# A change to a kernel

A Trainium2 kernel in raw Bass. Each change is traced through the code before it is run; then its result is given, and at the end why.

## The inputs

From the reference program:

~~~python
D_MODEL = 1024
BATCH = 1
SEQ = 256
DEPTH = 1
N_MIXERS = 2
ATT_HEADS = 8
ATT_HEAD_DIM = D_MODEL // ATT_HEADS
MOBA_BLOCK = 256
MOBA_TOPK = 3
MOBA_QUERY_CHUNK = 32
MLSTM_HEADS = 8
MLSTM_DV = D_MODEL // MLSTM_HEADS
MLSTM_DQK = MLSTM_DV // 2
MLSTM_CHUNK = 64
GATE_SOFTCAP = 15.0
D_FF = 4 * D_MODEL
RMS_EPS = 1e-6
N_ATTN_LAYERS = (DEPTH + N_MIXERS - 1) // N_MIXERS
N_MLSTM_LAYERS = DEPTH // N_MIXERS
DEPTH_2 = 2
CHUNK = 64
Q_BLOCK = 128
HEAD_DIM = 64
CONV_WIDTH = D_MODEL // 2
LRU_WIDTH = D_MODEL // 2
CONV_GROUPS = CONV_WIDTH // HEAD_DIM
LRU_HEADS = LRU_WIDTH // HEAD_DIM
SHORT_CONV_K = 3
LRU_CONV_K = 4
RG_C = 8.0
SB_HEADS = D_MODEL // HEAD_DIM
D_FF_2 = ((8 * D_MODEL // 3 + 255) // 256) * 256
N_MOD = 6
EPS = 1e-6
_drawn_inputs = setup_inputs
def setup_inputs(seed=0):
    out = dict(first_inputs(seed))
    for name, value in second_inputs(seed + 1).items():
        if name != "x":
            out[name + "_2"] = value
    return out
def setup_inputs(seed=0):
    import zlib
    import numpy as np
    out = dict(_drawn_inputs(seed))
    spreads = {}
    factors = {'l0_ada_b_2': 2.716,
     'l0_mix_norm_2': 8.0,
     'l0_conv_b_b_2': 64.0,
     'l0_rg_a_w_2': 3.487,
     'l0_rg_a_b_2': 64.0,
     'l0_rg_x_b_2': 64.0,
     'l0_ffn_norm_2': 64.0,
     'l1_ada_b_2': 4.141,
     'l1_mix_norm_2': 64.0,
     'l1_q_norm_2': 64.0,
     'l1_k_norm_2': 64.0,
     'l1_ffn_norm_2': 64.0,
     'l1_w_qkv_2': 2.669,
     'l1_w_out_2': 2.672}
    for name, (base, spread) in spreads.items():
        noise = np.random.default_rng([zlib.crc32(name.encode()), seed]).standard_normal(out[name].shape)
        drawn = base * np.exp(spread * noise) if base else spread * noise
        out[name] = __import__('jax').numpy.asarray(drawn.astype(out[name].dtype))
    for name, factor in factors.items():
        out[name] = (out[name] * factor).astype(out[name].dtype)
    return out
~~~

## The kernel

This version passes the check below. Parts that the changes do not touch are left out, as marked.

~~~python
from contextlib import ExitStack
import concourse.bass as bass
from concourse import mybir
F32 = mybir.dt.float32
F32R = mybir.dt.float32r
ALU = mybir.AluOpType
ACT = mybir.ActivationFunctionType
AX = mybir.AxisListType
P = 128
TOK = 256
NT = TOK // P
D = 1024
KB = D // P
CH = 512
HALF = 256
UNIT = 2048
# ... lines 17 to 33 left out
U_QKV1 = 0
U_WO1 = U_QKV1 + 12
U_MLP = U_WO1 + 4
U_WIN = U_MLP + 4 * NJ_MLP
U_WOUT0 = U_WIN + 10
U_SG0 = U_WOUT0 + 4
U_QKV2 = U_SG0 + 3 * NJ_SG
U_WOUT1 = U_QKV2 + 12
U_SG1 = U_WOUT1 + 4
U_END = U_SG1 + 3 * NJ_SG
R_CONV_A, R_CONV_B, R_CONV_BIAS, R_RG_A, R_RG_X, R_LAMBDA, N_ROWS = 0, 3, 7, 8, 9, 10, 11
def steps(text):
    return [(s[0], int(s[1:])) for s in text.split()]
ATT_STEPS = steps("""L1 U0 H2 L2 U1 H3 E0 L3 U2 H4 T0 L4 U3 H5 L5 E1 X0 G0 G1 U4 H6 L6 Y0 U5 H7 E2 S0 L7 G2 G3 G4 U6 H8 A0 S1 L8
    U7 H9 E3 L9 W0 A1 S2 U8 H10 W1 G5 L10 A2 S3 G6 U9 H11 E4 W2 L11 A3 S4 G7 U10 H12 W3 G8 L12 A4 S5 G9
    U11 E5 A5 W4 S6 V0 V1 V2 V3 S7 W5 H13 L13 A6 A7 G10 G11 U12 W6 W7 V4 V5 V6 V7 H14 L14 G12 U13 H15 J30 G13 J31 G14
    G15 U14 H16 L16 U15""")
STICK_STEPS = steps("""H4 L4 H5 L5 Q0 R0 N0 H6 L6 H7 L7 P4 H8 L8 P5 T0 B0 H9 L9 P6 H10 L10 P7 Q1 R1 N1 H11 L11 P8 H12 L12
    P9 T1 B1 H13 L13 P10 H14 L14 P11 Q2 R2 N2 H15 L15 P12 H16 L16 P13 T2 B2 H17 L17 P14 H18 L18 P15 Q3 R3 N3 H19
# ... lines 53 to 59 stand in the diff
ADA_ORDER = tuple(range(12)), (0, 1, 2, 3, 4, 5, 8, 9, 6, 7, 10, 11)
QKV_CHUNKS = (0, 2, 1, 3, 4, 5)
WIN_CHUNKS = (4, 3, 1, 2, 0)
OUT_LO_FIRST = ((0, 0), (1, 0), (0, 1), (1, 1))
OUT_HI_FIRST = ((0, 1), (1, 1), (0, 0), (1, 0))
def plus(base, i, per):
    return base if i is None else i * per + base
def block_program(nc, a, out):
    ctx = ExitStack()
    with ctx:
        def sb(name, shape, dt=F32):
            return ctx.enter_context(nc.sbuf_tensor(name, shape, dt))
        def ps(name, shape):
            return ctx.enter_context(nc.psum_tensor(name, shape, F32))
        def sem(name):
            return ctx.enter_context(nc.semaphore(name))
        w_raw = sb("w_raw", [P, SLOTS, PART])
        w_hi = sb("w_hi", [P, SLOTS, PART], F32R)
        w_lo = sb("w_lo", [P, SLOTS, PART], F32R)
# ... lines 79 to 84 left out
        aT_hi, aT_lo = aT[:, 0, :, :], aT[:, 1, :, :]
        hT_hi = sb("hT_hi", [P, 4, TOK], F32R)
# ... lines 87 to 98 left out
        sums = sb("sums", [P, 2])
# ... lines 100 to 118 left out
        SH_M, G_M, GATE_M, SH_F, G_F, GATE_F = (mod[:, c * D:(c + 1) * D] for c in range(6))
# ... lines 120 to 156 left out
        last_h = aT_hi[:, 0:4, :], aT_lo[:, 0:4, :]
# ... lines 158 to 163 left out
        def out_pairs(n):
# ... lines 165 to 167 left out
            return ub[:, n - 2, :].rearrange("p (b n) -> p b n", n=TOK), aT_hi[:, b, :], aT_lo[:, b, :]
        def sum_bank(m):
            if m in (18, 19):
                return acc[:, 2 + m % 2, :]
            if m < 8:
                return (tp[:, 1, :] if m < 4 else acc[:, 1, :], ub[:, 0, :], ub[:, 1, :], acc[:, 2, :])[m % 4]
            return (tp if m < 12 else ub)[:, m % 2, :]
        def flat(h):
            return h.rearrange("p b n -> p (b n)")
        apart = {2 * u + 1: tuple(flat(part) for part in pair) for u, pair in (
            (U_WO1 + 2, (hT_hi[:, :, :], hT_lo[:, :, :])),
            (U_WIN - 2, (aT_hi[:, 4:KB, :], aT_lo[:, 4:KB, :])),
            (U_WOUT0 + 2, (aT_hi[:, 4:KB, :], aT_lo[:, 4:KB, :])),
            (U_QKV2 - 1, (aT_hi[:, 4:KB, :], aT_lo[:, 4:KB, :])),
            (U_WOUT1 + 2, (aT_hi[:, 0:4, :], aT_lo[:, 0:4, :])))}
        before_in_slot = {v + SLOTS: v - SLOTS for v in apart}
        before_in_slot.update({2 * U_QKV2 + 1: 2 * U_QKV2 - 5, 2 * U_QKV2 + 3: 2 * U_QKV2 - 3})
        def slot_of(v):
            return (v + 2 * (v % 2) * (v > 2 * U_QKV2)) % SLOTS
        def rounded_part(v):
            return apart[v][0] if v in apart else w_hi[:, slot_of(v), :]
# ... lines 189 to 194 stand in the diff
            return banks.rearrange("p a (b n) -> p a b n", n=TOK)
        def blocks_of(banks):
            return banks.rearrange("p a (b n) -> p b a n", n=TOK)
        NORMS_T = 3, 5
        def norm_banks(k, t):
            if k in NORMS_T:
                return [acc[:, 2 * t, :], acc[:, 2 * t + 1, :]]
            if k == 1:
                return [acc[:, 0, :], acc[:, 1, :]]
            if k == 2:
                return [tp[:, 0, :], tp[:, 1, :]]
            return [ub[:, 0, :], ub[:, 1, :]] if t else [tp[:, 0, :], tp[:, 1, :]]
        x_loaded = [sem("x_loaded0"), sem("x_loaded1")]
        rows_loaded = sem("rows_loaded")
        small_loaded = sem("small_loaded")
        gain_spread = sem("gain_spread")
        gain_loaded = [sem(f"gain_loaded{n}") for n in range(8)]
        w_loaded = [sem(f"w_loaded{n}") for n in range(SLOTS)]
        hi_done = sem("hi_done")
        lo_done = sem("lo_done")
        w_used = sem("w_used")
# ... lines 216 to 223 left out
        ada_used = sem("ada_used")
        ada_sum = sem("ada_sum")
        ada_out = sem("ada_out")
        ada_hi = sem("ada_hi")
        ada_lo = sem("ada_lo")
# ... lines 229 to 328 left out
        def parts_to(u, i=None, per=0):
            return plus(2 * u, i, 2 * per)
# ... lines 331 to 334 left out
        def _(sp):
# ... lines 336 to 361 left out
            def load_ada(slot, rb, cols_of, before=None, i=None, per=0):
                if before is not None:
                    sp.wait_ge(ada_used, plus(before, i, per))
# ... lines 365 to 476 left out
            project_out(U_WOUT1, w_out1, OUT_LO_FIRST)
# ... lines 478 to 485 left out
        def _(pool):
# ... lines 487 to 497 left out
            def row_rstd(tiles=(0, 1)):
                for t in tiles:
                    n_rstd[0] += 1
                    pool.wait_ge(sq_done, n_rstd[0])
                    chained(pool.tensor_scalar(var[:, t:t + 1], sums[:, t:t + 1], 1.0 / D, EPS, ALU.mult, ALU.add))
# ... lines 503 to 525 left out
            for lo, n, q0 in ((0, P, 0), (P, TOK, P)):
                part = neg_dist[:, lo:lo + n]
                pool.affine_select(out=part, in_=part, compare_op=ALU.is_ge, fill=NEG, base=q0,
                                   pattern=[[-1, n]], channel_multiplier=1).then_inc(consts, 1)
            for step, n in ATT_STEPS:
                if step == "E" and n < 3:
                    start_sums(0, n)
            pool.wait_ge(o_ready, HEADS)
            pool.wait_ge(mix_used, 11)
            start_sums(1, 0, mod_next)
            half_var(0, 0)
            half_var(1, 0)
            half_var(0, 0)
            half_var(1, 0)
            half_var(0, 0)
            half_var(0, 0)
            half_var(1, 1)
            half_var(1, 0)
            row_rstd()
# ... lines 545 to 550 stand in the diff
            for last in (P - 1, SC - 1, SC + P - 1):
                pool.memset(stick_new[:, last:last + 1], 1.0).then_inc(new_sticks, 1)
            row_rstd()
            for q in range(2):
                c = slice(q * HALF, (q + 1) * HALF)
                pool.wait_ge(last_gated, q + 1)
                pool.tensor_tensor(x[:, 1, c], x[:, 1, c], xn[:, 1, c], ALU.add).then_inc(last_added, 1)
        @block.scalar
        def _(act):
            n_chain = [0]
            def chained(ins):
                n_chain[0] += 1
                ins.then_inc(act_chain, 1)
                act.wait_ge(act_chain, n_chain[0])
            def split_hi(u, i=None, per=0):
                if u >= U_END:
                    return
                for v in range(2 * u, 2 * u + 2):
                    split_part(v, i, per)
# ... lines 570 to 580 left out
            def row_square(t, src):
                n_sq[0] += 1
                act.activation(squares[:, t, :], src, ACT.Square, accum_out=sums[:, t:t + 1]).then_inc(sq_done, 1)
# ... lines 584 to 609 left out
            def norm_hi(k, t):
                for g in range(2):
                    act.wait_ge(nT_done, 4 * k + 2 * t + g + 1)
                    act.activation(aT_hi[:, 4 * g:4 * g + 4, t * P:(t + 1) * P],
                                   norm_banks(k, t)[g].rearrange("p (b n) -> p b n", n=P), ACT.Copy).then_inc(n_hi, 1)
            def ada_parts(layer, n0, n1):
                for n in range(n0, n1):
# ... lines 617 to 621 left out
                    act.activation(dst, sum_bank(12 * layer + n), ACT.Copy).then_inc(ada_out, 1)
            def copy_chunk(u, bank, ct):
                act.wait_ge(w_used, parts_to(u + 2))
# ... lines 625 to 627 left out
            def copy_features(u, bank, dst, b):
                act.wait_ge(w_used, parts_to(u + 2))
# ... lines 630 to 634 left out
            def copy_v(u, n):
                act.wait_ge(w_used, parts_to(u + 2))
                act.activation(vtok[:, 0, n * CH:(n + 1) * CH], acc[:, 2 * n, :], ACT.Copy).then_inc(v_a, 1)
            act.dma_start(gain[0:1, 0, :], gains[0].rearrange("(a n) -> a n", a=1)).then_inc(gain_loaded[0], 16)
            def first_norm(u):
# ... lines 640 to 642 left out
                for t in range(NT):
# ... lines 644 to 646 left out
                    chained(act.activation(log_var[:, t:t + 1], sums[:, t:t + 1], ACT.Ln, scale=1.0 / D, bias=eps[:, 0:1]))
# ... lines 648 to 652 left out
            def rounded(dst, src):
                act.activation(dst[0], src, ACT.Copy).then_inc(ada_hi, 1)
            for step, n in ATT_STEPS:
# ... lines 656 to 683 left out
                elif step == "V":
                    act.wait_ge(o_ready, n + 1)
                    act.activation(aT_hi[:, n, :], o_bank[n][:, 0:TOK], ACT.Copy).then_inc(o_hi, 1)
            def mlp_norm(u):
# ... lines 688 to 693 left out
                act.wait_ge(w_used, parts_to(u - 1))
# ... lines 695 to 714 left out
            def mlp_first(u):
                ada_parts(0, 2, 4)
                split_hi(u + 2)
                act.wait_ge(w_used, parts_to(u + 2))
# ... lines 719 to 723 left out
            def mlp_slice(u, j, i=None):
                split_hi(u + 2, i, 8)
                act.wait_ge(w_used, parts_to(u + 1, i, 8))
# ... lines 727 to 729 left out
                act.wait_ge(w_used, parts_to(u + 2, i, 8))
# ... lines 731 to 744 left out
                act.wait_ge(w_used, parts_to(u + 4, i, 8))
# ... lines 746 to 754 left out
            def win_norm(u):
# ... lines 756 to 766 left out
                act.wait_ge(w_used, parts_to(u))
# ... lines 768 to 783 left out
            for step, n in LRU_STEPS:
                if step == "H":
                    split_hi(U_WIN + n)
                elif step == "B":
                    if n == 6:
                        act.wait_ge(ada_used, 22)
# ... lines 790 to 793 left out
                elif step == "X":
                    if n == 0:
                        act.wait_ge(ada_used, 22)
                    else:
                        act.wait_ge(ada_sum, 10)
                    rounded(hT_sums, (G_F, GATE_F)[n])
                elif step == "W":
                    ada_parts(0, 10, 12)
                elif step == "E" and n == 1:
                    act.wait_ge(w_used, parts_to(U_WIN + 4))
# ... lines 804 to 809 left out
                elif step == "E":
                    act.wait_ge(w_used, parts_to(U_WIN + 2 * n + 2))
# ... lines 812 to 847 left out
                elif step == "Z" and n == 0:
                    act.wait_ge(lru_ya, 1)
                    act.activation(aT_hi[:, 0:LB, :], conv_a, ACT.Copy).then_inc(y_hi, 1)
            norm(U_SG0, 1, (0, 0, 2, 4))
            def swiglu(layer):
# ... lines 853 to 856 left out
                def first():
                    split_hi(u + 2)
                    act.wait_ge(w_used, parts_to(u + 2))
# ... lines 860 to 864 left out
                def one(v, j, i=None):
# ... lines 866 to 868 left out
                    act.wait_ge(w_used, parts_to(v + 1, i, 6))
                    act.wait_ge(act_h, plus(j0 + j, i, 2))
                    act.activation(sg_gate, ub[:, :, TOK:], ACT.Copy).then_inc(g_rest, 1)
                    split_part(2 * v + 5, i, 6)
                    act.wait_ge(g_sum, plus(g0 + j, i, 2))
                    act.wait_ge(h_ready, plus(j0 + j, i, 2))
                    act.activation(sg_silu, sg_gate, ACT.Silu).then_inc(act_h, 1)
                    split_part(2 * v + 6, i, 6)
                    act.wait_ge(w_used, parts_to(v + 2, i, 6))
                    act.activation(sg_up, tp[:, :, TOK:], ACT.Copy).then_inc(u_rest, 1)
                    split_part(2 * v + 7, i, 6)
                    hi(j, i)
                    if i is None and j == NJ_SG - 1:
                        return
                    split_part(2 * v + 8, i, 6)
                first()
                one(u + 2, 1)
                with act.Fori(0, (NJ_SG - 3) // 2) as i:
                    for q in range(2):
                        one(u + 5 + 3 * q, 2 + q, i)
# ... lines 889 to 894 stand in the diff
            for step, n in STICK_STEPS:
                if step == "H":
                    split_part(2 * U_QKV2 + n)
                elif step == "Q":
                    act.wait_ge(w_used, parts_to(U_QKV2 + 2 * n + 2))
                    if n >= 1:
                        act.wait_ge(qk_ss_done, n)
                    act.activation(qk_sq, acc[:, 2 * (n % 2):2 * (n % 2) + 2, :].rearrange("p t (h d) -> p (t h) d", d=SB_DH),
                                   ACT.Square).then_inc(qk_sq_done, 1)
                elif step == "N":
                    act.wait_ge(qk_ss_done, n + 1)
                    chained(act.activation(qk_rstd[:, :], qk_ss[:, :], ACT.Ln, scale=1.0 / SB_DH, bias=eps[:, 0:1]))
                    act.activation(qk_rstd[:, :], qk_rstd[:, :], ACT.Exp, scale=-0.5).then_inc(qk_rstd_done, 1)
                    if n == 3:
                        act.preload_act_table_set("sigmoid_and_others")
                elif step == "E":
                    copy_v(U_QKV2 + 2 * n, n - 4)
                elif step == "B":
                    copy_T(qkT, T0["qkv2"] + n, 4 * QKV_CHUNKS[n], qk_gain[:, n % 2:n % 2 + 1])
                elif step == "G":
                    act.wait_ge(z_masked, n + 1)
                    if n >= 1:
                        act.wait_ge(z_left, n)
                    z = ub[:, :, 0:SC]
                    act.activation(stick_keep.rearrange("p (h n) -> p h n", h=2), z, ACT.Sigmoid,
                                   scale=-SB_DH ** -0.5).then_inc(z_keep, 1)
                    if n >= 2:
                        act.wait_ge(wT_ready, n - 1)
                    act.activation(stick_w[:, n % 2, :].rearrange("p (h n) -> p h n", h=2), z, ACT.Sigmoid,
                                   scale=SB_DH ** -0.5).then_inc(z_beta, 1)
                elif step == "C":
                    act.wait_ge(wT_ready, n + 1)
                    act.activation(stick_wT[:, 2 * n:2 * n + 2, :], tp[:, :, 0:SC], ACT.Copy).then_inc(wT_copied, 1)
                elif step == "O":
# ... lines 929 to 934 stand in the diff
        def _(dve):
            n_chain = [0]
            def chained(ins):
                n_chain[0] += 1
                ins.then_inc(dve_chain, 1)
                dve.wait_ge(dve_chain, n_chain[0])
            def split_lo(u, i=None, per=0):
                if u >= U_END:
                    return
                for v in range(2 * u, 2 * u + 2):
                    split_part(v, i, per)
            def split_part(v, i=None, per=0):
                dve.wait_ge(hi_done, hi_count(v, i, per))
                dve.tensor_tensor(rest_part(v), w_raw[:, v % SLOTS, :], rounded_part(v).bitcast(F32),
                                  ALU.subtract).then_inc(lo_done, 1)
            def splits(u0, u1):
                for u in range(u0, u1):
                    split_lo(u)
            def bank_lo(dst, hi, bank):
                return dve.tensor_tensor(dst, bank, hi.bitcast(F32), ALU.subtract)
# ... lines 955 to 957 left out
            def norm_rows(t, g, shift, out=0):
# ... lines 959 to 961 left out
                for g in range(2):
                    if out:
                        dve.wait_ge(ada_out, out + g + 1)
# ... lines 965 to 967 left out
            def norm_lo(t, q):
                k = n_norm[0]
                n_norm[0] += t * q
                dve.wait_ge(n_hi, 4 * k + 2 * t + q + 1)
                part = (slice(None), slice(4 * q, 4 * q + 4), slice(t * P, (t + 1) * P))
                bank_lo(aT_lo[part], aT_hi[part], norm_banks(k, t)[q].rearrange("p (b n) -> p b n", n=P)).then_inc(n_lo, 1)
# ... lines 974 to 983 left out
            def mlp_norm(u, g_post, g):
# ... lines 985 to 995 left out
                dve.wait_ge(w_used, parts_to(u))
# ... lines 997 to 1004 left out
                norm_lo(0, 0)
                norm_lo(0, 1)
# ... lines 1007 to 1010 left out
                norm_lo(1, 0)
                norm_lo(1, 1)
            def win_norm(u, g_post, g, shift):
# ... lines 1014 to 1034 left out
                norm_lo(0, 0)
                residual(1)
                norm_lo(0, 1)
# ... lines 1038 to 1040 left out
                norm_lo(1, 0)
                norm_lo(1, 1)
# ... lines 1043 to 1045 left out
            def gate(t, g, n=None):
                part = columns(n)
                chained(dve.tensor_tensor(xn[:, t, part], acc_tile(t)[:, part], g[:, part], ALU.mult))
            def add_gated(t, n=None):
                part = columns(n)
                return dve.tensor_tensor(x[:, t, part], x[:, t, part], xn[:, t, part], ALU.add)
            def gated(t, g, n=None):
# ... lines 1053 to 1061 left out
            def gated_out(n, u_end, g_mod):
                dve.wait_ge(w_used, parts_to(u_end - 1))
                chained(gated(1, g_mod, 1))
                dve.wait_ge(half_done, n)
                gated(0, g_mod, 0).then_inc(x_ready, 1)
                dve.wait_ge(tile0_done, n + 1)
                gated(0, g_mod, 1).then_inc(x_ready, 1)
# ... lines 1069 to 1074 left out
                dve.wait_ge(w_used, parts_to(u_end))
                chained(gated_quarter(3, g_mod))
                added_quarter(3).then_inc(x_ready, 1)
            def gated_norm(n, u_end, g_mod, g, shift):
                dve.wait_ge(half_done, n)
                gated(0, g_mod, 0)
                dve.wait_ge(tile0_done, n + 1)
                gated(0, g_mod, 1).then_inc(x_ready, 1)
# ... lines 1083 to 1087 left out
                dve.wait_ge(w_used, parts_to(u_end))
# ... lines 1089 to 1093 left out
                norm_lo(0, 0)
                norm_lo(0, 1)
                norm_rows(1, g, shift)
                split_part(2 * u_end + 2)
                norm_lo(1, 0)
                norm_lo(1, 1)
                split_part(2 * u_end + 3)
            def gated_norm_halves(n, u_end, g_mod, g, shift, out):
                split_part(2 * u_end)
                dve.wait_ge(tile0_first, n // 2 + 1)
                gated(0, g_mod, 0)
                if out:
                    split_part(2 * u_end + 1)
                dve.wait_ge(tile0_done, n + 1)
                gated(0, g_mod, 1).then_inc(x_ready, 1)
                dve.wait_ge(x_ready, 2 * n + 1)
                norm_scale(0, g)
                dve.wait_ge(w_used, parts_to(u_end - 1))
                gated(1, g_mod, 0)
                norm_rows(0, g, shift, out)
                if not out:
# ... lines 1115 to 1124 stand in the diff
                split_part(2 * u_end + 3)
                norm_lo(1, 1)
            def ada(slot, loads, third, col, before, i=None, per=0, step=0, src=None, dst=None):
                dve.wait_ge(ada_loaded[slot], plus(16 * loads, i, 16 * step))
                if before:
                    dve.wait_ge(ada_used, plus(before, i, per))
                part = mod[:, third * UNIT:(third + 1) * UNIT] if dst is None else dst
                dve.scalar_tensor_tensor(part, ada_slot[slot] if src is None else src, silu_c[:, bass.ds(col, 1)], part,
                                         ALU.mult, ALU.add).then_inc(ada_used, 1)
            def ada_mix(n):
                if n == 0:
                    dve.wait_ge(cols_done, 2)
                    dve.wait_ge(ada_bias, 16 * 3)
                dve.wait_ge(mix_loaded[n % 6], 16 * (n // 6 + 1))
                if n >= 2:
                    dve.wait_ge(mix_used, n - 1)
                part = mod[:, n % 2 * D:(n % 2 + 1) * D]
                dve.scalar_tensor_tensor(part, mix_slot[n % 6], silu_c[:, n // 2:n // 2 + 1], part,
                                         ALU.mult, ALU.add).then_inc(mix_used, 1)
            n_rests = [0]
            def rounded_rest(dst, src):
                n_rests[0] += 1
                dve.wait_ge(ada_hi, n_rests[0])
                dve.tensor_tensor(dst[1], src, dst[0].bitcast(F32), ALU.subtract).then_inc(ada_lo, 1)
            def ada_gain(layer, c, out):
                dve.wait_ge(ada_out, out)
                g = 4 + 2 * layer + (c == 4)
                dve.wait_ge(gain_loaded[g], 16)
                part = mod[:, c * D:(c + 1) * D]
                dve.scalar_tensor_tensor(part, part, 1.0, gain[:, g % 4, :], ALU.add, ALU.mult).then_inc(ada_gain_done, 1)
            def copy_chunk(u, bank, ct):
                dve.wait_ge(w_used, parts_to(u + 2))
# ... lines 1157 to 1159 left out
            def copy_features(u, bank, dst, b):
                dve.wait_ge(w_used, parts_to(u + 2))
# ... lines 1162 to 1166 left out
            def copy_v(u, n):
                dve.wait_ge(w_used, parts_to(u + 2))
                dve.tensor_copy(vtok[:, 1, n * CH:(n + 1) * CH], acc[:, 2 * n + 1, :]).then_inc(v_v, 1)
            for t in range(NT):
# ... lines 1171 to 1178 left out
                norm_lo(t, 0)
                norm_lo(t, 1)
# ... lines 1181 to 1213 left out
            for step, n in ATT_STEPS:
# ... lines 1215 to 1236 left out
                elif step == "V":
                    dve.wait_ge(o_hi, n + 1)
                    bank_lo(aT_lo[:, n, :], aT_hi[:, n, :], o_bank[n][:, 0:TOK]).then_inc(o_lo, 1)
# ... lines 1240 to 1258 left out
            def mlp_sum(j, h, i=None):
                part = gbuf[:, 2 * h:2 * h + 2, :]
                dve.wait_ge(m_rest, plus(2 * j + h - 1, i, 4))
                dve.tensor_tensor(part, part, (ub, tp)[h][:, :, 0:TOK], ALU.add).then_inc(m_sum, 1)
# ... lines 1263 to 1323 left out
            for step, n in LRU_STEPS:
# ... lines 1325 to 1334 left out
                elif step == "X":
                    rounded_rest(hT_sums, (G_F, GATE_F)[n])
                elif step == "F":
                    for m in (8, 9):
                        dve.wait_ge(ada_sum, m + 1)
                        dve.tensor_copy(mod[:, m * CH:(m + 1) * CH], sum_bank(m)).then_inc(ada_out, 1)
                elif step == "I":
                    dve.wait_ge(ada_out, 10)
# ... lines 1343 to 1355 left out
                elif step == "K":
# ... lines 1357 to 1372 left out
                elif step == "R":
                    dve.wait_ge(lru_yb, 1)
                    dve.wait_ge(y_hi, 1)
                    dve.tensor_tensor(hT_lo[:, :, :], lru_h, hT_hi[:, :, :].bitcast(F32),
                                      ALU.subtract).then_inc(y_lo, 1)
# ... lines 1378 to 1381 left out
                elif step == "Z":
                    dve.wait_ge(y_hi, 2)
                    dve.tensor_tensor(aT_lo[:, 0:LB, :], conv_a, aT_hi[:, 0:LB, :].bitcast(F32),
                                      ALU.subtract).then_inc(y_lo, 1)
            dve.wait_ge(ada_gain_done, 2)
            gated_norm_halves(2, U_SG0, GATE_M, G_F, SH_F, 0)
            def swiglu(layer):
# ... lines 1389 to 1414 left out
                    split_part(2 * v + 6, i, 6)
                    dve.wait_ge(u_rest, plus(g0 + j, i, 2))
                    dve.tensor_tensor(sg_up, sg_up, tp[:, :, 0:TOK], ALU.add).then_inc(u_sum, 1)
                    dve.wait_ge(u_sum, plus(g0 + j, i, 2))
                    dve.wait_ge(act_h, plus(j0 + j + 1, i, 2))
                    dve.tensor_tensor(sg_h, sg_silu, sg_up, ALU.mult).then_inc(h_ready, 1)
                    split_part(2 * v + 7, i, 6)
                    hidden_lo(j, i)
                    if i is None and j == NJ_SG - 1:
                        return
                    split_part(2 * v + 8, i, 6)
                first()
                one(u + 2, 1)
                if layer == 0:
                    ada_gain(1, 1, 16)
                    dve.wait_ge(ada_bias, 96)
                with dve.Fori(0, (NJ_SG - 3) // 2) as i:
                    for q in range(2):
                        one(u + 5 + 3 * q, 2 + q, i, kb=q if layer == 0 else None)
# ... lines 1434 to 1439 stand in the diff
            dve.wait_ge(small_loaded, 16 * 8)
            def qk_norm(c):
                src = acc[:, 2 * (c % 2):2 * (c % 2) + 2, :].rearrange("p t (h d) -> p (t h) d", d=SB_DH)
                dst = tokbuf[:, (T0["qkv2"] + c) % 2, :, :].rearrange("p t (h d) -> p (t h) d", d=SB_DH)
                dve.wait_ge(qk_rstd_done, c + 1)
                if c >= 2:
                    dve.wait_ge(cT1, T0["qkv2"] + c - 1)
                dve.tensor_tensor(dst, src, qk_rstd[:, :].unsqueeze(2).broadcast_to([P, 16, SB_DH]),
                                  ALU.mult).then_inc(chunk_v, 1)
            def stick_mask(p):
                dve.wait_ge(z_ready, p + 1)
                diag = ub[:, :, :].rearrange("p a (b n) -> p (a b) n", n=TOK)[:, :, 0:P]
                dve.tensor_tensor(diag, diag, sb_mask[:, :].unsqueeze(1).broadcast_to([P, 4, P]), ALU.add).then_inc(z_masked, 1)
            def stick_left_of(p):
                n = 2 * SC - 1
                if p >= 1:
                    dve.wait_ge(z_w, p)
                dve.wait_ge(z_keep, p + 1)
# ... lines 1458 to 1466 left out
            for step, n in STICK_STEPS:
                if step == "L":
                    split_part(2 * U_QKV2 + n)
                elif step == "R":
                    dve.wait_ge(qk_sq_done, n + 1)
                    dve.reduce_sum(qk_ss[:, :], qk_sq, AX.X).then_inc(qk_ss_done, 1)
                elif step == "E":
                    copy_v(U_QKV2 + 2 * n, n - 4)
                elif step == "N":
                    qk_norm(n)
                elif step == "B":
                    copy_T(qkT, T0["qkv2"] + n, 4 * QKV_CHUNKS[n], qk_gain[:, n % 2:n % 2 + 1])
                elif step == "M":
                    stick_mask(n)
                elif step == "A":
                    stick_left_of(n)
                elif step == "D":
                    stick_weights(n)
                elif step == "O":
# ... lines 1486 to 1491 stand in the diff
            dve.wait_ge(ada_out, 24)
            gated_out(5, U_END, gate_ffn)
        @block.tensor
        def _(pe):
            def part_ready(v, i=None, per=0):
                pe.wait_ge(lo_done, plus(v + 1, i, 2 * per))
            def project_tile(v, t, k, outp, op_hi, op_lo, start, stop):
                wh, wl, q = rounded_part(v), rest_part(v), slice(t * P, (t + 1) * P)
                for n in range(2):
                    c = slice(n * CH, (n + 1) * CH)
                    pe.matmul(outp, op_hi[:, k + n, q], wh[:, c], start=start and n == 0, stop=False)
                    pe.matmul(outp, op_hi[:, k + n, q], wl[:, c], start=False, stop=False)
                    last = pe.matmul(outp, op_lo[:, k + n, q], wh[:, c], start=False, stop=stop and n == 1)
                return last
            def project(u, h, bank, i=None, per=0, first=0, operand=None, lo_count=0, parts=(0, 1)):
                op_hi, op_lo = operand or (aT_hi[:, 4 * h:4 * h + 4, :], aT_lo[:, 4 * h:4 * h + 4, :])
                if lo_count:
                    for q in range(2):
# ... lines 1510 to 1615 left out
            def project_T(u, h, banks, i=None, per=0):
                for q in range(2):
                    v = 2 * u + q
                    part_ready(v, i, per)
                    for f in range(2):
                        outp = banks[f][:, h * TOK:(h + 1) * TOK]
                        for k in range(4):
                            c, b = slice(k * HALF + f * P, k * HALF + (f + 1) * P), 4 * q + k
                            wh, wl = rounded_part(v)[:, c], rest_part(v)[:, c]
                            pe.matmul(outp, wh, aT_hi[:, b, :], start=b == 0, stop=False)
                            pe.matmul(outp, wh, aT_lo[:, b, :], start=False, stop=False)
                            last = pe.matmul(outp, wl, aT_hi[:, b, :], start=False, stop=b == KB - 1)
                    last.then_inc(w_used, 1)
            def project_T_wide(u, banks, i=None, per=0):
                for q in range(2):
                    v = 2 * u + q
                    part_ready(v, i, per)
                    for f in range(2):
                        for k in range(4):
                            c, b = slice(k * HALF + f * P, k * HALF + (f + 1) * P), 4 * q + k
                            pe.matmul(banks[f], rounded_part(v)[:, c], aT[:, :, b, :], start=b == 0, stop=False)
                            last = pe.matmul(banks[f][:, 0:TOK], rest_part(v)[:, c], aT_hi[:, b, :], start=False,
                                             stop=b == KB - 1)
                    last.then_inc(w_used, 1)
            def entry(u, banks, behind_T0, before_T1, gated=False, ada_parts=0, tile1_out=0):
                k = n_norm[0]
                n_norm[0] += 1
                def products(t, p, op, w, begin=False, end=False):
                    v, blocks = 2 * u + p, 4 if gated else 2
                    part = w(v)
                    for n in range(blocks):
                        b = 4 * (p % 2) + n if gated else 2 * p + n
                        out = banks[t][:, HALF * (p // 2):HALF * (p // 2 + 1)] if gated else banks[t]
                        width = HALF if gated else CH
                        last = pe.matmul(out, op[:, b, t * P:(t + 1) * P], part[:, n * width:(n + 1) * width],
                                         start=begin and n == 0, stop=end and n == blocks - 1)
                    return last
                def half(t, p):
                    pe.wait_ge(n_hi, 4 * k + 2 * t + 1 + (p % 2 if gated else p // 2))
                norm_T(k, 0)
                behind_T0()
                for t in range(NT):
                    hi, lo = rounded_part, rest_part
                    order = ((0, hi), (0, lo), (1, hi), (1, lo), (2, hi), (3, hi)) if gated else (
                        (0, hi), (1, hi), (0, lo), (1, lo), (2, hi), (3, hi))
                    if t == 1 and tile1_out:
                        pe.wait_ge(ada_out, tile1_out)
                    for p, w in order:
# ... lines 1664 to 1668 left out
                        products(t, p, aT_hi, w, p == 0 and w is hi)
                    if t == 0:
                        for p in range(4):
                            if p == 2:
                                if ada_parts:
                                    pe.wait_ge(ada_out, ada_parts)
                                before_T1()
                                norm_T(k, 1)
                            pe.wait_ge(n_lo, 4 * k + 1 + (p % 2 if gated else p // 2))
                            products(0, p, aT_lo, rounded_part)
                    elif not gated:
                        pe.wait_ge(n_lo, 4 * k + 3)
                        for p in range(2):
                            products(1, p, aT_lo, rounded_part).then_inc(w_used, 1)
                    else:
                        for p in range(2):
                            pe.wait_ge(n_lo, 4 * k + 3 + p)
                            products(1, p, aT_lo, rounded_part).then_inc(w_used, 1)
                pe.wait_ge(n_lo, 4 * k + 4)
                for p in range(2, 4):
                    part_ready(2 * u + p)
                    products(0, p, aT_hi, rest_part, end=p == 3)
                    products(1, p, aT_hi, rest_part)
                    products(1, p, aT_lo, rounded_part, end=p == 3).then_inc(w_used, 1)
# ... lines 1693 to 1705 left out
            def out_last(u, order, lo_count=0, sums=()):
                v, h = 2 * u + 4, order[2][1]
                op_hi, op_lo = aT_hi[:, 4 * h:4 * h + 4, :], aT_lo[:, 4 * h:4 * h + 4, :]
# ... lines 1709 to 1736 left out
                if sums:
                    ada_sums(1, *sums)
# ... lines 1739 to 1757 left out
            entry(U_QKV1, (acc[:, 0, :], acc[:, 1, :]), no_sums, no_sums)
# ... lines 1759 to 1770 left out
            for step, n in ATT_STEPS:
# ... lines 1772 to 1800 left out
                    pe.wait_ge(cT_v, C0["qkv1"] + (4 if n >= HEADS // 2 else 2))
                    if n >= 2:
                        pe.wait_ge(s_max, n - 1)
                    scores(n, qkT[:, n, :], qkT[:, HEADS + n, :]).then_inc(s_ready, 1)
                elif step == "W":
                    pe.wait_ge(s_norm, 2 * n + 2)
                    pe.wait_ge(cT_a, C0["qkv1"] + chunks)
                    pe.wait_ge(cT_v, C0["qkv1"] + chunks)
                    if n >= 2:
                        pe.wait_ge(pT_copied, n - 1)
                    weights_T(n, prob[:, n % 4, :]).then_inc(pT_ready, 1)
                    weights = n + 1
                elif step == "V":
                    pe.wait_ge(v_a, 2)
                    pe.wait_ge(v_v, 2)
                    pe.wait_ge(pT_copied, HEADS if n >= 6 else n + 1)
                    if n >= 4:
                        pe.wait_ge(s_max, HEADS)
                    f = slice(n * DH, (n + 1) * DH)
# ... lines 1820 to 1836 stand in the diff
                    if m >= 8 and m not in (18, 19):
                        pe.wait_ge(ada_out, m - 1)
                    of = mod_next if layer and c < 4 else mod
                    pe.matmul(sum_bank(m), ones[:, :], of[:, c * CH:(c + 1) * CH], start=True,
                              stop=True).then_inc(ada_sum, 1)
            pe.wait_ge(consts, 2)
            pe.wait_ge(mix_used, 16)
            ada_sums(0, 0, 2)
            entry(U_MLP, tp_banks, lambda: ada_sums(0, 2, 3), lambda: ada_sums(0, 3, 4), tile1_out=1)
            pe.wait_ge(ada_out, 4)
            def mlp_slice(j, i=None):
                u = U_MLP + 4 * j - 2
                if j > 1:
                    pe.wait_ge(m_sum, plus(2 * j - 3, i, 4))
                project_T_wide(u, ub_banks, i, 8)
                if j > 1:
                    pe.wait_ge(m_sum, plus(2 * j - 2, i, 4))
                else:
                    pe.wait_ge(h_ready, 1)
                    hidden_T(htok, acc)
                project_T_wide(u + 1, tp_banks, i, 8)
# ... lines 1858 to 1869 left out
            pe.wait_ge(ada_used, 22)
            pe.wait_ge(post_scaled, 3)
            ada_sums(0, 4, 6)
            entry(U_WIN, (acc[:, 0, :], acc[:, 1, :]), lambda: ada_sums(0, 6, 7), lambda: ada_sums(0, 7, 8), tile1_out=5)
            for step, n in LRU_STEPS:
                if step == "U" and 1 < n < 10:
                    c = n // 2
                    if n == 2:
                        pe.wait_ge(ada_out, 8)
# ... lines 1879 to 1891 left out
                    if n < 12:
                        out_unit(U_WOUT0, OUT_HI_FIRST, n - 10, (hT_hi, hT_lo), lo_count=1 - n % 2)
                    elif n == 12:
                        out_last(U_WOUT0, OUT_HI_FIRST, 2)
                elif step == "S":
                    if n == 1:
                        pe.wait_ge(ada_out, 10)
                    rounded_sums(8 + 2 * n, hT_halves(), n + 1)
                elif step == "T":
                    pe.wait_ge(chunk_a, T0["win"] + 1)
                    pe.wait_ge(chunk_v, T0["win"] + 1)
                    chunk_T(T0["win"], C0["win"])
                elif step == "G":
                    pe.wait_ge(small_loaded, 16 * 8)
                    pe.wait_ge(lru_xr, 1)
                    if n == 1:
                        pe.wait_ge(lru_r, 1)
                    for b in range(LB):
                        last = pe.matmul(ub[:, b // 2, (b % 2) * TOK:(b % 2 + 1) * TOK], rg_w[:, n, b, :],
# ... lines 1911 to 1923 stand in the diff
                    if j > 1:
                        pe.wait_ge(g_sum, plus(g0 + j - 1, i, 2))
                    project_T_wide(v, ub_banks, i, 6)
                    if j > 1:
                        pe.wait_ge(u_sum, plus(g0 + j - 1, i, 2))
                    else:
                        pe.wait_ge(h_ready, j0 + 1)
                        hidden_T(sg_h, acc)
                    project_T_wide(v + 1, tp_banks, i, 6)
                    pe.wait_ge(hT_lo_done, plus(j0 + j, i, 2))
                    down(v + 2, (j - 1) % 2, i, 6, first=j == 1, left=last_left if i is None and j == NJ_SG - 1 else (),
                         close=close)
                one(1)
                with pe.Fori(0, (NJ_SG - 3) // 2) as i:
                    for q in range(2):
                        one(2 + q, i)
                one(NJ_SG - 1, close=layer == 1)
                if layer:
                    pe.wait_ge(g_sum, g0 + NJ_SG - 1)
# ... lines 1943 to 1950 stand in the diff
            def third_sum():
                pe.wait_ge(tile1_gated, 1)
                ada_sums(1, 6, 7)
            entry(U_QKV2, (acc[:, 0, :], acc[:, 1, :]), third_sum, last_sum, ada_parts=18)
            def pair_scores(p):
                for q, k, lo in ((slice(0, P), slice(0, P), 0), (slice(P, TOK), slice(0, TOK), P)):
                    for e in range(2):
                        f = slice(SB_DH * e, SB_DH * (e + 1))
                        last = pe.matmul(ub[:, e, lo:lo + k.stop], qkT[f, p, q], qkT[f, KB + p, k], start=True, stop=True)
                return last
            def pair_weighted(p):
                out = pair_out(p)
                for v, q, w in ((0, slice(0, TOK), slice(0, TOK)), (1, slice(P, TOK), slice(TOK, SC))):
                    for e in range(2):
                        f = slice(SB_DH * e, SB_DH * (e + 1))
                        last = pe.matmul(out[f, q], vtok[:, v, p * P + SB_DH * e:p * P + SB_DH * (e + 1)],
                                         stick_wT[:, 2 * p + e, w], start=v == 0, stop=v == 1)
                return last
            for step, n in STICK_STEPS:
                if step == "P" and n < 24:
                    c = n // 4
                    if n == 4:
                        pe.wait_ge(ada_out, 20)
# ... lines 1974 to 1977 left out
                elif step == "P":
# ... lines 1979 to 1983 left out
                    if n < 28:
                        out_unit(U_WOUT1, OUT_LO_FIRST, n // 2 - 12, (hT_hi, hT_lo), parts=(n % 2,))
                    elif n == 28:
                        out_last(U_WOUT1, OUT_LO_FIRST, sums=(8, 10))
# ... lines 1988 to 2034 left out
~~~

## The check

Each version is built for the chip and then run in the instruction-level simulator with its race detector on. The run must end, and the outputs must be finite and agree with the reference within bounds. A version can fail by a data race, a semaphore race, a deadlock, NaN or inf, wrong values, a read of memory that it has not written, or a refusal by the build. The simulator fills memory that was never written with NaN and refuses most reads of bytes that still belong to an earlier tile.

## Change 1, to the kernel above

~~~diff
--- before.py
+++ after.py
@@ -53,7 +53,7 @@
     P16 S0 M0 L19 G0 H20 A0 P17 T3 S1 M1 H21 D0 L20 G1 A1 P18 W0 S2 M2 D1 B3 H22 C0 G2 L21 A2
     P19 W1 S3 M3 D2 H23 C1 G3 L22 A3 P20 W2 S4 M4 D3 H24 C2 E4 G4 L23 A4 P21 W3 S5 V0 V1 M5 D4 H25 C3 G5 L24 A5 O0
     P22 W4 S6 V2 V3 M6 D5 H26 C4 G6 L25 A6 O1 P23 W5 S7 E5 M7 D6 H27 C5 G7 L26 A7 D7 P24 W6 H28 L27 C6
-    P25 W7 L28 V4 V5 C7 O2 H29 L29 P26 V6 V7 O3 H30 L30 P27 H31 L31 P28 H32 P29 H33 P30""")
+    P25 W7 L28 V4 V5 C7 O2 H29 L29 P26 V6 V7 O3 H30 L30 P27 H31 L31 P28 K0 H32 P29 H33 P30""")
 LRU_STEPS = steps("""B6 U0 H2 L2 U1 H3 E0 L3 M6 U2 H4 T0 L4 C0 B7 U3 H5 E1 L5 U4 H6 G0 L6 M7 X0 U5 H7 S0 F0 X1 G1 D0 E2
     L7 U6 S1 H8 L8 D1 U7 H9 L9 Q0 E3 P0 U8 H10 W1 Y0 L10 R0 J0 U9 H11 E4 L11 K0 U10 H12 Z0 L12 Z1
     U11 H13 L13 I0 U12 H14 U13""")
@@ -189,6 +189,7 @@
         def rest_part(v):
             return apart[v][1] if v in apart else w_lo[:, slot_of(v), :]
         hT_sums = flat(hT_hi[:, :, :]), flat(hT_lo[:, :, :])
+        aT_sums = flat(aT_hi[:, 0:4, :]), flat(aT_lo[:, 0:4, :])
         def ada_of(j, t):
             return 3 * (j % 2) + t
         def blocks_in(banks):
@@ -545,6 +546,8 @@
             pool.wait_ge(xn_done, 16)
             start_sums(1, 1)
             start_sums(1, 2)
+            pool.wait_ge(ada_hi, 3)
+            pool.tensor_tensor(aT_sums[1], GATE_M, aT_sums[0].bitcast(F32), ALU.subtract).then_inc(ada_lo, 1)
             row_rstd()
             pool.wait_ge(ada_gain_done, 3)
             chained(pool.memset(stick_new, 0.0))
@@ -889,6 +892,8 @@
                 one(u + 3 * NJ_SG - 4, NJ_SG - 1)
                 split_hi(u + 3 * NJ_SG)
             swiglu(0)
+            act.wait_ge(ada_used, 40)
+            rounded(aT_sums, GATE_M)
             norm(U_QKV2, 1, (4, 4, 6, 8))
             act.wait_ge(small_loaded, 16 * 8)
             act.preload_act_table_set("natural_log_exp_and_others")
@@ -929,6 +934,10 @@
                     act.wait_ge(so_ready, 2 * n + 2)
                     bank, hi, _ = out_pairs(n)
                     act.activation(hi, bank, ACT.Copy).then_inc(so_hi, 1)
+                elif step == "K":
+                    act.wait_ge(ada_used, 40)
+                    act.wait_ge(w_used, parts_to(U_WOUT1 + 2))
+                    rounded(hT_sums, GATE_F)
             norm(U_SG1, 1, (8, 8, 10, 12))
             swiglu(1)
         @block.vector
@@ -1115,10 +1124,10 @@
                     split_part(2 * u_end + 1)
                 dve.wait_ge(w_used, parts_to(u_end))
                 gated(1, g_mod, 1).then_inc(x_ready, 1)
+                norm_lo(0, 0)
+                norm_lo(0, 1)
                 dve.wait_ge(x_ready, 2 * n + 2)
                 norm_scale(1, g)
-                norm_lo(0, 0)
-                norm_lo(0, 1)
                 norm_rows(1, g, shift)
                 split_part(2 * u_end + 2)
                 norm_lo(1, 0)
@@ -1434,6 +1443,7 @@
                 one(u + 3 * NJ_SG - 4, NJ_SG - 1)
                 split_lo(u + 3 * NJ_SG)
             swiglu(0)
+            n_rests[0] += 1
             dve.wait_ge(ada_gain_done, 3)
             gated_norm(3, U_QKV2, gate_ffn, G_M, SH_M)
             ada_gain(1, 4, 20)
@@ -1486,6 +1496,8 @@
                     dve.wait_ge(so_hi, n + 1)
                     bank, hi, lo = out_pairs(n)
                     bank_lo(lo, hi, bank).then_inc(so_lo, 1)
+                elif step == "K":
+                    rounded_rest(hT_sums, GATE_F)
             dve.wait_ge(ada_gain_done, 4)
             gated_norm_halves(4, U_SG1, GATE_M, G_F, SH_F, 20)
             swiglu(1)
@@ -1820,17 +1832,17 @@
                     weighted(o_bank[n][:, 0:TOK], probT[:, n, :], vtok[:, 0, f], vtok[:, 1, f]).then_inc(o_ready, 1)
             ub_banks = ub[:, 0, :], ub[:, 1, :]
             tp_banks = tp[:, 0, :], tp[:, 1, :]
-            def rounded_sums(m, halves, n):
+            def rounded_sums(m, halves, n, of=(0, 1)):
                 pe.wait_ge(ada_lo, n)
-                for i in range(2):
+                for i in of:
                     hi, lo = (part[i] for part in halves)
                     out = sum_bank(m + i) if len(hi.shape) == 2 else blocks_of_bank(sum_bank(m + i), hi.shape[-1])
                     pe.matmul(out, ones_r[:, :], hi, start=True, stop=False)
                     pe.matmul(out, ones_r[:, :], lo, start=False, stop=True).then_inc(ada_sum, 1)
             def blocks_of_bank(bank, n):
                 return bank.rearrange("p (b n) -> p b n", n=n)
-            def hT_halves():
-                return [[part[:, i * CH:(i + 1) * CH] for i in range(2)] for part in hT_sums]
+            def hT_halves(sums=hT_sums):
+                return [[part[:, i * CH:(i + 1) * CH] for i in range(2)] for part in sums]
             def ada_sums(layer, n0, n1):
                 for n in range(n0, n1):
                     c, m = ADA_ORDER[layer][n], 12 * layer + n
@@ -1911,13 +1923,18 @@
                                          xr[:, b, :], start=True, stop=True)
                     last.then_inc(lru_gate, 1)
             pe.wait_ge(ada_used, 24)
+            def gate_sum(h):
+                pe.wait_ge(ada_out, 21 + h)
+                rounded_sums(22, hT_halves(), 4, (h,))
             def swiglu(layer):
                 u, j0, g0 = SG_U[layer], H0[layer], S0[layer]
                 last_left = () if layer else (2 * ((NJ_SG - 2) % 2) + 1,)
-                m = 8 * layer
                 if not layer:
                     ada_sums(1, 0, 2)
-                entry(u, tp_banks, lambda: ada_sums(1, m + 2, m + 3), lambda: ada_sums(1, m + 3, m + 4), gated=True)
+                if layer:
+                    entry(u, tp_banks, lambda: gate_sum(0), lambda: gate_sum(1), gated=True)
+                else:
+                    entry(u, tp_banks, lambda: ada_sums(1, 2, 3), lambda: ada_sums(1, 3, 4), gated=True)
                 pe.wait_ge(ada_out, (16, 24)[layer])
                 def one(j, i=None, close=False):
                     v = u + 3 * j - 1
@@ -1943,8 +1960,8 @@
                 pe.wait_ge(hT_hi_done, j0 + NJ_SG)
                 down(u + 3 * NJ_SG - 1, (NJ_SG - 1) % 2, lo_count=j0 + NJ_SG, final=True, left=last_left, quarters=layer == 1)
             swiglu(0)
-            pe.wait_ge(ada_used, 40)
-            ada_sums(1, 4, 6)
+            pe.wait_ge(ada_out, 16)
+            rounded_sums(16, hT_halves(aT_sums), 3)
             def last_sum():
                 pe.wait_ge(x_ready, 8)
                 ada_sums(1, 7, 8)
~~~

### Trace

1. The diff, hunk by hunk.
 - STICK_STEPS gains `K0` between `P28` and `H32`.
 - `aT_sums` names blocks 0 to 3 of `aT_hi` and `aT_lo`, flattened to [P, 1024].
 - Pool: wait `ada_hi` 3, subtract into `aT_sums[1]`, increment `ada_lo`.
 - ACT after `swiglu(0)`: wait `ada_used` 40, round GATE_M into `aT_sums[0]`, increment `ada_hi`.
 - ACT step K: wait `ada_used` 40 and `w_used`, round GATE_F into `hT_hi`.
 - DVE `gated_norm_halves`: `norm_lo(0, 0)` and `norm_lo(0, 1)` move ahead of `norm_scale(1, g)`.
 - DVE: `n_rests` is bumped by one; step K calls `rounded_rest(hT_sums, GATE_F)`.
 - PE: `rounded_sums` gains `of`, `hT_halves` gains `sums`, and `gate_sum` is new. Sums 22/23 and 16/17 change from `ada_sums` to hi/lo pairs, and the PE wait on `ada_used` 40 goes.

2. Counts of `ada_hi` and `ada_lo`. LRU steps X0 and X1 take both to 2. ACT's new `rounded(aT_sums, GATE_M)` makes `ada_hi` 3; Pool waits for 3 and makes `ada_lo` 3; PE runs `rounded_sums(16, ..., 3)`. At K0 ACT makes `ada_hi` 4. DVE's `n_rests` goes 2, 3 by the bump, then 4 inside `rounded_rest`, so it waits for 4 and makes `ada_lo` 4, which `gate_sum` waits for. The numbers agree.

3. Two engines now increment `ada_lo`. Could DVE's fourth arrive before Pool's third and meet the wait for 3? ACT's K0 first waits `w_used` to `parts_to(U_WOUT1 + 2)`. PE reaches that count only after its own wait for `ada_lo` 3. So the fourth increment follows the third and the wait on it. DVE's first two were waited for by PE in step S. No wait can be met by another set of increments.

4. Sums and banks. `ADA_ORDER[1]` at 4 and 5 is c = 4, 5, columns 2048 to 3071, which is GATE_M. At 10 and 11 it is c = 10, 11, columns 5120 to 6143, GATE_F. Both have c >= 4, so the old source was `mod` also. Banks: `sum_bank(16)` is `ub[:, 0]`, 17 is `ub[:, 1]`, 22 and 23 the same pair. The old waits were `ada_out` m - 1: 15, 16, 21, 22. The new ones are 16 for both and `21 + h`, no weaker. `rounded_sums` still increments `ada_sum` once per sum, on the second matmul, so the total through m = 23 stays 24. Each output is 512 fp32, one bank.

5. Is `aT_hi[:, 0:4]` free when ACT writes GATE_M there? In the last trip v = u + 3*NJ_SG - 4, and ACT waits `parts_to(v + 2)`, which covers units v and v + 1, the last `project_T_wide` reads of `aT`. The weight part kept apart for `U_QKV2 - 1` lies in blocks 4 to 7, disjoint. `last_h` also names blocks 0 to 3, and its uses are left out. A swiglu unit yields 256 hidden features, two blocks, with `down` given a parity, which fits the four blocks of `hT`; a four-block hidden slice is the MLP's size. The printed lines show no swiglu read of `last_h`. Pool writes `aT_lo` only after `ada_hi` 3, so it inherits ACT's order.

6. When is that area rewritten? ACT's `norm_hi` waits `nT_done`, raised in `entry(U_QKV2)`, issued by PE after `rounded_sums`. The Trainium skill's TensorE page states that matmuls start and complete in program order, so the sum's reads are over. DVE's `norm_lo` follows `n_hi`. Pool's read of `aT_sums[0]` precedes `ada_lo` 3. These overwrites are ordered.

7. GATE_M's bytes: DVE's last update is covered by `ada_used` 40 at ACT, and Pool and PE inherit it through `ada_hi` 3 and `ada_lo` 3. ACT's copy back into `mod` waits for `ada_sum`, hence after both readers. The removed PE wait also protected `third_sum` and `last_sum`; the chain `ada_used` 40, `ada_hi` 3, `ada_lo` 3 replaces it.

8. Does Pool's wait hold up something that ACT or DVE needs to reach `ada_hi` 3? The three printed `row_rstd()` calls fit SG0, QKV2 and SG1, and the new lines sit ahead of the second. The transfers of `start_sums(1, 1)` and `(1, 2)` come earlier, so DVE's `ada_bias` 96 does not wait on this. ACT needs only `ada_used` 40, from DVE's swiglu loop. No cycle. The operands are SBUF, legal for Pool, and fp32 to F32R is the subtraction DVE performs.

9. K0 on ACT: does its wait starve PE? Units U_WOUT1 and U_WOUT1 + 1 need parts 24 to 27, and H31 and L31 both come ahead of K0, as do O0 to O3. So PE can finish P27, and even P28 has its parts 28 to 31. `out_last` takes h = 1, blocks 4 to 7 of `aT`, so after P27 nothing in that projection reads `hT`. ACT's `hT_hi` and DVE's `hT_lo` writes are therefore free. The next writers of `hT` are swiglu(1)'s, behind `hidden_T`, which PE issues after both `gate_sum` calls.

10. `gate_sum` in `entry`: `ada_lo` 4 comes from DVE's K, before `gated_norm_halves(4, ...)`. `ada_out` 21 and 22 come from sums 20 and 21, issued with `out_last`; DVE's `norm_rows(0, ..., 20)` needs those same counts. Nothing there waits on sums 22 or 23.

11. The moved `norm_lo`. It waits `n_hi` 4k + 1 and 4k + 2, tile 0 only. Tile 0's rows are issued before it, and x_ready 2n + 2 is already raised by `gated(1, g_mod, 1)`, so a square of tile 1 ahead of `norm_hi` on ACT can run. `n_norm` grows by `t * q`, which is 0 for both calls. The `aT_lo` write sits behind `w_used` of `u_end`, which also covers the apart part in blocks 0 to 3.

12. `norm_scale(1, g)` now directly precedes `norm_rows(1, ...)`. Does that expose a read after write on DVE? The Trainium skill's VectorE page says DRAIN does not make this safe without a semaphore or an intervening op. The two `norm_lo` calls gave no completion wait on `norm_scale`; their waits are on ACT. The bodies of `norm_scale` and `norm_rows` are left out, so whether one of them waits is undecided. The kernel's style (`ada_mix` waits even across one intervening op) suggests a wait inside.

13. The forecast is a pass. The riskiest new access is the rounding of GATE_M into blocks 0 to 3 of `aT`, closed by ACT's `w_used` wait at `parts_to(v + 2)` before and `nT_done` after. The remaining doubts are the hidden users of `last_h` and the hidden wait around `norm_scale`, both of which would show as a data race.

Verdict before the run: it passes the check (chance of passing: 77 in 100).

### Result

The version passed the check.

## Why change 1 passed

A near version failed with a data race:

~~~text
RaceCondition: Single-core race (core 0)
READ(hT_hi) without proper synchronization with prior op WRITE(hT_hi) which is Activation instruction #508, but this READ is only synchronized with Activation instructions through #507.
Prior Instruction I-2116 : ACT Activation wait:S[w_used]>=218 out=[dt.float32r@hT_hi_set:[[1024, 128], [1, 1024]]] in=[dt.float32@mod_set+5120:[[6144, 128], [1, 1024]], 0, 1, 0] func=ActivationFunctionType.Copy  update:S[ada_hi]++1
[cut]
~~~

From that version to this one:

~~~diff
--- before.py
+++ after.py
@@ -1444,4 +1444,5 @@
                 split_lo(u + 3 * NJ_SG)
             swiglu(0)
+            n_rests[0] += 1
             dve.wait_ge(ada_gain_done, 3)
             gated_norm(3, U_QKV2, gate_ffn, G_M, SH_M)
~~~

The place that the near version breaks is the DVE's wait at `K0`. `rounded_rest` takes its wait value from a Python counter, `n_rests`. That counter matches `ada_hi` only while the DVE subtracts after every rounding by ACT.

LRU steps X0 and X1 take both to 2. The third rounding, `rounded(aT_sums, GATE_M)`, raises `ada_hi` to 3, but Pool subtracts its rest, so the DVE makes no call. The fourth is `rounded(hT_sums, GATE_F)` at `K0`. The added `n_rests[0] += 1` stands for the third, so the DVE waits for 4.

The near version lacks that line. Its DVE waits only for `ada_hi` 3, already met by the GATE_M rounding before `norm(U_QKV2, ...)`. The message names the result: a read of `hT_hi` not ordered after ACT #508 (I-2116), which copies `mod_set+5120` (GATE_F) under `w_used` 218 and updates `ada_hi`. The printed part of the message does not name the reader, but the line that differs changes only the wait of the DVE's subtraction at `K0`.

The rule comes from the code and the message: where a read is ordered only by a wait on the semaphore that the write increments, that wait must reach the increment of the write it reads. `ada_lo` would total 4 either way, so the `rounded_sums(22, hT_halves(), 4, (h,))` wait would not expose the slip. On a chip the near version could subtract a stale `hT_hi` from GATE_F; not run.

The trace in hindsight. Step 2 decided it: it counted `ada_hi` to 4 and `n_rests` as "2, 3 by the bump, then 4", the exact line the near version lacks. Step 13 called the GATE_M rounding the riskiest access; the near run shows the DVE's count was a real one too, and step 2 had closed it.

Step 5 (the users of `last_h`), step 7 (the wait of ACT's copy back into `mod`), step 8 (the bodies of `start_sums`) and step 12 (the bodies of `norm_scale` and `norm_rows`) rested on left-out lines or on style. The pass settles the doubts of steps 5 and 12 for the simulator only; nothing was run on a chip.

To carry over. When one of a series of roundings counted by a build-time counter is handed to another engine, recount the counter that the remaining engine waits with, and check that its next wait reaches the increment of the write it reads.
